# Loading layer 0's first input-projection weight block in two halves, with the tensor engine starting on the first half

A Trainium2 kernel in raw Bass, reviewed for correctness before it was run.

## The reference

~~~python
import math
import jax, jax.numpy as jnp
from jax import lax
import numpy as np
D_MODEL = 1024
BATCH = 1
SEQ = 256
DEPTH = 2
GRID_W = 64
CTX_LEN = 256
D_SSM = 512
SSM_GROUP = 16
N_SSM_GROUPS = D_SSM // SSM_GROUP
SSM_STATE = 64
D_CONV = 512
CONV_WIDTH = 31
CONV_PAD = CONV_WIDTH // 2
D_MIX = D_SSM + D_CONV
D_IN = D_SSM + 2 * D_CONV
D_FF = 2816
N_EXPERTS = 8
TOP_K = 2
D_FF_EXPERT = 2816
N_MOD = 6
EPS = 1e-6
DT_MIN = 1e-3
DT_MAX = 1e-1
kernel_name = "hybrid_s5_conformer_moe_dit"
def rmsnorm(x, g):
    x32 = x.astype(jnp.float32)
    y = x32 * lax.rsqrt(jnp.mean(x32 * x32, axis=-1, keepdims=True) + EPS)
    return (y * g.astype(jnp.float32)).astype(x.dtype)
def layernorm(x, g, b):
    x32 = x.astype(jnp.float32)
    mu = jnp.mean(x32, axis=-1, keepdims=True)
    xc = x32 - mu
    y = xc * lax.rsqrt(jnp.mean(xc * xc, axis=-1, keepdims=True) + EPS)
    return (y * g.astype(jnp.float32) + b.astype(jnp.float32)).astype(x.dtype)
def modulate(h, shift, scale):
    return h * (1 + scale) + shift
def s5_discretize(lam_re, lam_im, log_dt, b_re, b_im):
    lam = lax.complex(lam_re.astype(jnp.float32), lam_im.astype(jnp.float32))
    dt = jnp.exp(log_dt.astype(jnp.float32))[:, None]
    lam_bar = jnp.exp(lam * dt)
    b = lax.complex(b_re.astype(jnp.float32), b_im.astype(jnp.float32))
    b_bar = ((lam_bar - 1.0) / lam)[..., None] * b
    return lam_bar, b_bar
def diag_scan(lam_bar, bu, h0, reverse):
    if h0 is not None:
        idx = bu.shape[1] - 1 if reverse else 0
        bu = bu.at[:, idx].add(lam_bar * h0)
    a = jnp.broadcast_to(lam_bar, bu.shape)
    def combine(left, right):
        a_l, b_l = left
        a_r, b_r = right
        return a_l * a_r, a_r * b_l + b_r
    _, h = lax.associative_scan(combine, (a, bu), reverse=reverse, axis=1)
    return h
def s5_glu(y, d_skip, u, w_glu, b_glu, dtype):
    y = y + d_skip.astype(jnp.float32) * u.astype(jnp.float32)
    z = jax.nn.gelu(y)
    out = z * jax.nn.sigmoid(z @ w_glu.astype(jnp.float32) + b_glu.astype(jnp.float32))
    return out.astype(dtype)
def s5_bidirectional(u_lat, u_ctx, lam_re, lam_im, log_dt, b_re, b_im, c_re, c_im,
                     d_skip, w_glu, b_glu, need_ctx):
    dtype = u_lat.dtype
    def to_groups(u):
        return u.astype(jnp.float32).reshape(u.shape[0], u.shape[1], N_SSM_GROUPS, SSM_GROUP).astype(jnp.complex64)
    ug_lat, ug_ctx = to_groups(u_lat), to_groups(u_ctx)
    y_lat = jnp.zeros(u_lat.shape, jnp.float32)
    y_ctx = jnp.zeros(u_ctx.shape, jnp.float32)
    for direction in range(2):
        reverse = direction == 1
        lam_bar, b_bar = s5_discretize(lam_re[direction], lam_im[direction], log_dt[direction],
                                       b_re[direction], b_im[direction])
        cmat = lax.complex(c_re[direction].astype(jnp.float32), c_im[direction].astype(jnp.float32))
        s_ctx = diag_scan(lam_bar, jnp.einsum('blgh,gph->blgp', ug_ctx, b_bar), None, reverse)
        s_end = s_ctx[:, 0] if reverse else s_ctx[:, -1]
        s_lat = diag_scan(lam_bar, jnp.einsum('blgh,gph->blgp', ug_lat, b_bar), s_end, reverse)
        y_lat = y_lat + jnp.einsum('blgp,ghp->blgh', s_lat, cmat).real.reshape(u_lat.shape)
        if need_ctx:
            y_ctx = y_ctx + jnp.einsum('blgp,ghp->blgh', s_ctx, cmat).real.reshape(u_ctx.shape)
    out_lat = s5_glu(y_lat, d_skip, u_lat, w_glu, b_glu, dtype)
    out_ctx = s5_glu(y_ctx, d_skip, u_ctx, w_glu, b_glu, dtype) if need_ctx else None
    return out_lat, out_ctx
def conformer_conv(v, g, w_dw, b_dw, ln_g, ln_b):
    a = v * jax.nn.sigmoid(g)
    y = lax.conv_general_dilated(a, w_dw[:, None, :].astype(a.dtype), window_strides=(1,),
                                 padding=[(CONV_PAD, CONV_PAD)],
                                 dimension_numbers=('NWC', 'WIO', 'NWC'),
                                 feature_group_count=D_CONV) + b_dw
    return jax.nn.silu(layernorm(y, ln_g, ln_b))
def hybrid_mixer(a_lat, a_ctx, w_in, lam_re, lam_im, log_dt, b_re, b_im, c_re, c_im, d_skip,
                 w_glu, b_glu, conv_w, conv_b, ln_g, ln_b, w_out, need_ctx):
    p_lat = a_lat @ w_in
    p_ctx = a_ctx @ w_in
    s_lat, s_ctx = s5_bidirectional(p_lat[..., :D_SSM], p_ctx[..., :D_SSM], lam_re, lam_im, log_dt,
                                    b_re, b_im, c_re, c_im, d_skip, w_glu, b_glu, need_ctx)
    cv_lat = conformer_conv(p_lat[..., D_SSM:D_SSM + D_CONV], p_lat[..., D_SSM + D_CONV:],
                            conv_w, conv_b, ln_g, ln_b)
    y_lat = jnp.concatenate([s_lat, cv_lat], axis=-1) @ w_out
    if not need_ctx:
        return y_lat, None
    cv_ctx = conformer_conv(p_ctx[..., D_SSM:D_SSM + D_CONV], p_ctx[..., D_SSM + D_CONV:],
                            conv_w, conv_b, ln_g, ln_b)
    y_ctx = jnp.concatenate([s_ctx, cv_ctx], axis=-1) @ w_out
    return y_lat, y_ctx
def swiglu(h, w_gate, w_up, w_down):
    return (jax.nn.silu(h @ w_gate) * (h @ w_up)) @ w_down
def moe_swiglu(h, w_router, b_router, w_gate, w_up, w_down):
    logits = (h @ w_router).astype(jnp.float32) + b_router.astype(jnp.float32)
    top_v, top_i = lax.top_k(logits, TOP_K)
    top_w = jax.nn.softmax(top_v, axis=-1)
    gates = jnp.sum(jax.nn.one_hot(top_i, N_EXPERTS, dtype=jnp.float32) * top_w[..., None], axis=-2)
    gates = gates.astype(h.dtype)
    out = jnp.zeros(h.shape, h.dtype)
    for e in range(N_EXPERTS):
        out = out + gates[..., e:e + 1] * swiglu(h, w_gate[e], w_up[e], w_down[e])
    return out
def setup_inputs(seed: int = 0) -> dict:
    key = jax.random.key(seed)
    ks = iter(jax.random.split(key, 48))
    f32 = jnp.float32
    def nrm(shape, s):
        return s * jax.random.normal(next(ks), shape, f32)
    n_dense = (DEPTH + 1) // 2
    n_moe = DEPTH // 2
    G, P, H = N_SSM_GROUPS, SSM_STATE, SSM_GROUP
    return {
        "x": nrm((BATCH, SEQ, D_MODEL), 1.0),
        "c": nrm((BATCH, D_MODEL), 1.0),
        "ctx": nrm((BATCH, CTX_LEN, D_MODEL), 1.0),
        "c_ctx": nrm((D_MODEL,), 1.0),
        "w_ada": nrm((DEPTH, D_MODEL, N_MOD * D_MODEL), 0.5 * D_MODEL ** -0.5),
        "b_ada": nrm((DEPTH, N_MOD * D_MODEL), 0.02),
        "g_pre_mix": 1.0 + nrm((DEPTH, D_MODEL), 0.05),
        "g_post_mix": 1.0 + nrm((DEPTH, D_MODEL), 0.05),
        "g_pre_ffn": 1.0 + nrm((DEPTH, D_MODEL), 0.05),
        "g_post_ffn": 1.0 + nrm((DEPTH, D_MODEL), 0.05),
        "w_in": nrm((DEPTH, D_MODEL, D_IN), D_MODEL ** -0.5),
        "ssm_lam_re": -0.5 + nrm((DEPTH, 2, G, P), 0.01),
        "ssm_lam_im": jnp.pi * jnp.arange(P, dtype=f32) + nrm((DEPTH, 2, G, P), 0.01),
        "ssm_log_dt": jax.random.uniform(next(ks), (DEPTH, 2, G), f32, math.log(DT_MIN), math.log(DT_MAX)),
        "ssm_b_re": nrm((DEPTH, 2, G, P, H), (2 * H) ** -0.5),
        "ssm_b_im": nrm((DEPTH, 2, G, P, H), (2 * H) ** -0.5),
        "ssm_c_re": nrm((DEPTH, 2, G, H, P), (2 * P) ** -0.5),
        "ssm_c_im": nrm((DEPTH, 2, G, H, P), (2 * P) ** -0.5),
        "ssm_d": nrm((DEPTH, D_SSM), 1.0),
        "ssm_w_glu": nrm((DEPTH, D_SSM, D_SSM), D_SSM ** -0.5),
        "ssm_b_glu": nrm((DEPTH, D_SSM), 0.02),
        "conv_w": nrm((DEPTH, CONV_WIDTH, D_CONV), CONV_WIDTH ** -0.5),
        "conv_b": nrm((DEPTH, D_CONV), 0.02),
        "conv_ln_g": 1.0 + nrm((DEPTH, D_CONV), 0.05),
        "conv_ln_b": nrm((DEPTH, D_CONV), 0.02),
        "w_out": nrm((DEPTH, D_MIX, D_MODEL), D_MIX ** -0.5),
        "ffn_w_gate": nrm((n_dense, D_MODEL, D_FF), D_MODEL ** -0.5),
        "ffn_w_up": nrm((n_dense, D_MODEL, D_FF), D_MODEL ** -0.5),
        "ffn_w_down": nrm((n_dense, D_FF, D_MODEL), D_FF ** -0.5),
        "moe_w_router": nrm((n_moe, D_MODEL, N_EXPERTS), D_MODEL ** -0.5),
        "moe_b_router": nrm((n_moe, N_EXPERTS), 0.01),
        "moe_w_gate": nrm((n_moe, N_EXPERTS, D_MODEL, D_FF_EXPERT), D_MODEL ** -0.5),
        "moe_w_up": nrm((n_moe, N_EXPERTS, D_MODEL, D_FF_EXPERT), D_MODEL ** -0.5),
        "moe_w_down": nrm((n_moe, N_EXPERTS, D_FF_EXPERT, D_MODEL), D_FF_EXPERT ** -0.5),
    }
def reference(x, c, ctx, c_ctx, w_ada, b_ada, g_pre_mix, g_post_mix, g_pre_ffn, g_post_ffn, w_in,
              ssm_lam_re, ssm_lam_im, ssm_log_dt, ssm_b_re, ssm_b_im, ssm_c_re, ssm_c_im, ssm_d,
              ssm_w_glu, ssm_b_glu, conv_w, conv_b, conv_ln_g, conv_ln_b, w_out,
              ffn_w_gate, ffn_w_up, ffn_w_down, moe_w_router, moe_b_router, moe_w_gate, moe_w_up, moe_w_down):
    silu_c = jax.nn.silu(c)[:, None, :]
    silu_cc = jax.nn.silu(c_ctx)[None, None, :]
    h_lat, h_ctx = x, ctx
    for l in range(DEPTH):
        need_ctx = l < DEPTH - 1
        mod_lat = jnp.split(silu_c @ w_ada[l] + b_ada[l], N_MOD, axis=-1)
        mod_ctx = jnp.split(silu_cc @ w_ada[l] + b_ada[l], N_MOD, axis=-1)
        a_lat = modulate(rmsnorm(h_lat, g_pre_mix[l]), mod_lat[0], mod_lat[1])
        a_ctx = modulate(rmsnorm(h_ctx, g_pre_mix[l]), mod_ctx[0], mod_ctx[1])
        y_lat, y_ctx = hybrid_mixer(a_lat, a_ctx, w_in[l], ssm_lam_re[l], ssm_lam_im[l], ssm_log_dt[l],
                                    ssm_b_re[l], ssm_b_im[l], ssm_c_re[l], ssm_c_im[l], ssm_d[l],
                                    ssm_w_glu[l], ssm_b_glu[l], conv_w[l], conv_b[l], conv_ln_g[l],
                                    conv_ln_b[l], w_out[l], need_ctx)
        h_lat = h_lat + mod_lat[2] * rmsnorm(y_lat, g_post_mix[l])
        if need_ctx:
            h_ctx = h_ctx + mod_ctx[2] * rmsnorm(y_ctx, g_post_mix[l])
        f_lat = modulate(rmsnorm(h_lat, g_pre_ffn[l]), mod_lat[3], mod_lat[4])
        if l % 2 == 0:
            i = l // 2
            ffn = lambda h, i=i: swiglu(h, ffn_w_gate[i], ffn_w_up[i], ffn_w_down[i])
        else:
            i = l // 2
            ffn = lambda h, i=i: moe_swiglu(h, moe_w_router[i], moe_b_router[i], moe_w_gate[i],
                                            moe_w_up[i], moe_w_down[i])
        h_lat = h_lat + mod_lat[5] * rmsnorm(ffn(f_lat), g_post_ffn[l])
        if need_ctx:
            f_ctx = modulate(rmsnorm(h_ctx, g_pre_ffn[l]), mod_ctx[3], mod_ctx[4])
            h_ctx = h_ctx + mod_ctx[5] * rmsnorm(ffn(f_ctx), g_post_ffn[l])
    return h_lat
_drawn_inputs = setup_inputs
def setup_inputs(seed=0):
    import zlib
    import numpy as np
    out = dict(_drawn_inputs(seed))
    spreads = {}
    factors = {'ctx': 34.79,
     'c_ctx': 31.432,
     'ssm_lam_re': 39.102,
     'ssm_b_glu': 8.0,
     'conv_ln_b': 3.591,
     'moe_b_router': 4.301,
     'ssm_b_re': 3.178,
     'ssm_b_im': 3.179,
     'ssm_c_im': 3.546}
    for name, (base, spread) in spreads.items():
        noise = np.random.default_rng([zlib.crc32(name.encode()), seed]).standard_normal(out[name].shape)
        drawn = base * np.exp(spread * noise) if base else spread * noise
        out[name] = __import__('jax').numpy.asarray(drawn.astype(out[name].dtype))
    for name, factor in factors.items():
        out[name] = (out[name] * factor).astype(out[name].dtype)
    return out
~~~

## The kernel before

This version passed the check below.

Parts that the change does not touch are left out, as marked.

~~~python
from contextlib import ExitStack
import concourse.bass as bass
from concourse import mybir
ALU = mybir.AluOpType
ACT = mybir.ActivationFunctionType
AX_X = mybir.AxisListType.X
F32 = mybir.dt.float32
I32 = mybir.dt.int32
U32 = mybir.dt.uint32
P = 128
HP = 64
TWO_PI = 6.283185307179586
PI = 3.1415925
ROUND = 12582912.0
TWO_PI_HI = 6.28125
TWO_PI_MID = 0.0019350051879882812
TWO_PI_LO = 3.0199159819e-07
UNROUTED = 4096.0
def hybrid_backbone(nc, x, c, ctx_in, c_ctx, w_ada, b_ada, g_pre_mix, g_post_mix, g_pre_ffn, g_post_ffn, w_in,
                    lam_re, lam_im, log_dt, b_re, b_im, c_re, c_im, ssm_d, w_glu, b_glu, conv_w, conv_b,
                    ln_g, ln_b, w_out, ffn_gate, ffn_up, ffn_down, router_w, router_b, moe_gate, moe_up,
                    moe_down, out):
    _, S, D = x.shape
    T = 2 * S
    L = w_ada.shape[0]
    KC = D // P
    DS = ssm_d.shape[1]
    MC = DS // P
    G, NS, GH = b_re.shape[2:]
    Q = G // 2
    HQ = Q // 2
    CL = P // GH
    NJ = T // CL
    NB = 8
    CW = conv_w.shape[1]
    PAD = CW // 2
    FF = ffn_gate.shape[2]
    FN = FF // P
    NM = w_ada.shape[2] // P
    NE = router_w.shape[2]
    FE = moe_gate.shape[3]
    EPS = 1e-6
    LAT = slice(S, T)
    ALL = slice(0, T)
    assert (S, D, L, DS, G, NS, GH, FN) == (256, 1024, 2, 512, 32, 64, 16, 22) and FE == FF
    with ExitStack() as stack:
        sems = {}
        def sem(name):
            if name not in sems:
                sems[name] = stack.enter_context(nc.semaphore(name))
            return sems[name]
        def sb(name, shape, dt=F32):
            return stack.enter_context(nc.sbuf_tensor(name, shape, dt))
        hT = sb("hT", [P, KC, T])
        aT = sb("aT", [P, KC, T])
        SLOT = KC * 512
        ring = sb("ring", [P, 4 * SLOT])
        WORK = 18944
        work = sb("work", [P, WORK])
        apad = sb("apad", [P, MC, 2, S + 2 * PAD])
        ps = stack.enter_context(nc.psum_tensor("ps", [P, 8, 512], F32))
# ... lines 62 to 66 left out
        E = view(0, [2, 2, HQ, (CL + 1) * GH], "d r q x")
        Wst = view(4608, [2, 2, HQ, P], "d r q x")
        K = view(8704, [2, 2, 4, P], "f a q x")
# ... lines 70 to 74 left out
        X = view(14848, [2, 2, NB, HQ, NB], "d r i q b")
        T1 = view(14848, [G, 4, GH], "g i h")
        U = view(16896, [G, NJ], "g j")
        GO = view(16896, [MC, T], "m t")
# ... lines 79 to 93 left out
        NH = NE // 2
        NW = 1
        NM_ = NH - NW
        TP = P // 4
        TINY = NE - 1
        SLOTS = [P] * NW + [HP + TP] * NM_ + [HP] * NM_ + [TP]
        SLOT0 = [sum(SLOTS[0:r_]) for r_ in range(NE + 1)]
        NSLOTS = SLOT0[NE]
# ... lines 102 to 186 left out
        def table(l, h, qq, d):
            if qq == 0:
                return Fq[:, d]
            if h and l:
                v = apad[:, :, 0, 0:S] if d == 0 else aT[:, MC:KC, 0:S]
                return v.rearrange("p q (r x) -> p r q x", r=2)
# ... lines 193 to 198 left out
        ORDER = [0, PAD]
# ... lines 200 to 202 left out
        MT = MC - 1
        OWN_TAPS = [(16, 23), (10, 14)]
# ... lines 205 to 209 left out
        def cols(w, a, b, at=0):
            return at, w.shape[0] // P, b - a, w[:, a:b].rearrange("(k p) n -> p k n", p=P)
        FU = FN // 2
        FH = KC // 2
# ... lines 214 to 219 left out
        PRODUCTS = (1, 5, 2, 6, 3, 7, 4)
# ... lines 221 to 226 left out
        NU = 2 * D
        BLOCKS = 4
        steps, used, at = [], [], {}
        def add_block(l, u, b):
            at["ada", l, u, b] = len(steps)
            steps.append([(0, 2, NU, w_ada[l, 2 * P * b:2 * P * b + 2 * P, NU * u:NU * u + NU]
                           .rearrange("(k p) n -> p k n", p=P))])
# ... lines 234 to 237 left out
        UNITS = [(0, 0), (0, 1), (0, 2), (1, 0), (1, 1), (1, 2)]
        early = work[:, 0:2 * NU].rearrange("p (k n) -> p k n", k=2)
        add_unit(0, 0, BLOCKS - 1)
        for l in range(L):
            at["in", l] = len(steps)
            steps += [[cols(w_in[l], 512 * i, 512 * i + 512)] for i in range(3)]
            used += [(f"u_done{l}", 4), (f"vg_done{l}", MC), (f"vg_done{l}", MC)]
            if l == 0:
                for unit in UNITS[1:3]:
                    add_unit(*unit)
            else:
                add_unit(*UNITS[5])
            at["glu", l] = len(steps)
            steps += [[cols(w_glu[l], 0, DS)]]
            used += [(f"glu_done{l}", MC)]
            at["out", l] = len(steps)
            steps += [[cols(w_out[l], 512 * i, 512 * i + 512)] for i in range(2)]
            used += [(f"y_done{4 * l + 1}", 4 * i + 4) for i in range(2)]
            if l == 0:
                add_unit(*UNITS[3])
                for i in range(FU):
                    at["ffn", i] = len(steps)
                    steps.append([cols(w, FF // 2 * h + P * i, FF // 2 * h + P * i + P, 2048 * j + 1024 * h)
                                  for j, w in enumerate((ffn_gate[0], ffn_up[0])) for h in range(2)])
                    used.append(("ffn_p", 14 * i + 14))
                at["down"] = len(steps)
                steps += [[cols(ffn_down[0], P * i, P * i + P)] for i in range(KC)]
                used += [("y_done3", i + 1) for i in range(KC)]
                add_unit(*UNITS[4])
        grouped = {at["glu", l]: w_glu[l] for l in range(L)}
        grouped.update({at["out", l] + i: w_out[l][:, 512 * i:512 * i + 512] for l in range(L) for i in range(2)})
        landed = []
        per_slot = [0, 0, 0]
        for n, s in enumerate(steps):
            per_slot[n % 3] += 16 * (len(s) if n not in grouped else MC + (grouped[n].shape[0] > DS))
            landed.append(per_slot[n % 3])
        def by_group(w, axis):
            if axis == 0:
                return w.rearrange("(h q a c) n -> h a q c n", h=2, a=2, c=GH)
            return w.rearrange("p (h q a c) -> p h a q c", h=2, a=2, c=GH)
        def weights(n, i=0):
            a, k, w, _ = steps[n][i]
            return slot(n)[:, a:a + k * w].rearrange("p (k w) -> p k w", k=k)
        def sorted_glu(l):
            return slot(at["glu", l])[:, MC * DS:2 * MC * DS].rearrange("p (k w) -> p k w", k=MC)
        def norm_cols(n):
            return LAT if n > 4 else ALL
        def streams(cs):
            return [(1, LAT)] if cs == LAT else [(0, slice(0, S)), (1, LAT)]
        flat_pad = apad[:].rearrange("p m i t -> p (m i t)")[:, 0:2 * D]
        ftok = flat_pad.rearrange("p (i n) -> p i n", i=2)
        CHUNK = [(0, 1024), (1024, 1024), (2048, 768)]
        NC = len(CHUNK)
        PAIRS = [(1, 4), (0, 6), (2, 5), (3, TINY)]
        LAST = PAIRS[-1][0]
        items = [(r, c) for pair in PAIRS[:-1] for c in range(NC) for r in pair]
        items += [(r, c) for r in PAIRS[-1] for c in range(NC)]
        NI = len(items)
        ALONE = NI - NC
        SPREADS = 4 * NH + 4
        END = (5, 6, 0, 1)
        assert LAST >= NW
        def big(i):
            return items[i][0] < NH
        def heavy(i):
            return items[i][0] < NW
        def tiny(i):
            return items[i][0] == TINY
# ... lines 306 to 324 left out
        def hidden(i):
# ... lines 326 to 328 left out
            if tiny(i):
                return [(slice(0, TP * (w // 256)), 0, 0, 256)]
            if not big(i):
                return [(slice(0, P), 0, 0, w // 2)]
            if w == 1024:
                return [(slice(0, P), 0, 0, 768)]
            return [(slice(0, P), 0, 0, w // 2), (slice(0, TP * (w // 256)), 512, w // 2, 256)]
        NBUF = 12
# ... lines 337 to 350 left out
        EARLY = NBUF - 1
        LATE_FROM = 2 * EARLY
# ... lines 353 to 373 left out
        MOVED = KC + 4
# ... lines 375 to 377 left out
        W_BANKS = (2, 3, 4, 0)
        R_BANKS = (0, 1, 2, 3)
        ADA_BANK = {(0, 1): 5, (0, 2): 4, (1, 2): 5}
        def tables_k(queue, l, h, qq):
            n = 4 * l + 2 * h + qq
            R = R_of[qq]
            queue.wait_ge(sem("r_ready"), n + 1)
            if 2 * l + h:
                queue.wait_ge(sem("y_chunks"), 2 * (2 * l + h))
            for s in range(CL):
                row = slice(GH * s, GH * s + GH)
                queue.dma_start(K[row, qq, :, :, GH * s:P].rearrange("p a q x -> p (a q) x"),
                                R[row, 0, :, :, 0:P - GH * s].rearrange("p a q x -> p (a q) x")).then_inc(sem(f"k_in{qq}"), 16)
                if s:
                    queue.dma_start(K[row, qq, :, :, 0:GH * s].rearrange("p a q x -> p (a q) x"),
                                    R[row, 1, :, :, P - GH - GH * s:P - GH].rearrange("p a q x -> p (a q) x"))\
                        .then_inc(sem(f"k_in{qq}"), 16)
        block = stack.enter_context(nc.Block())
        @block.sync
        def _(sp):
            def load(n):
                if n >= 3:
                    name, count = used[n - 3]
                    sp.wait_ge(sem(name), count)
                if n in grouped:
                    src = by_group(grouped[n][0:DS], 0)
                    for k in range(MC):
                        sp.dma_start(weights(n)[:, k, :], src[k // 2, k % 2]).then_inc(sem(f"ring_in{n % 3}"), 16)
                    if grouped[n].shape[0] > DS:
                        sp.dma_start(weights(n)[:, MC:KC, :], grouped[n][DS:].rearrange("(k p) n -> p k n", p=P))\
                            .then_inc(sem(f"ring_in{n % 3}"), 16)
                    return
                for i, (_, _, _, src) in enumerate(steps[n]):
                    sp.dma_start(weights(n, i), src).then_inc(sem(f"ring_in{n % 3}"), 16)
            def load_b(l):
                for i, w in enumerate((b_re, b_im)):
                    for d in range(2):
                        for a in range(2):
                            sp.dma_start(Braw[HP * a:HP * a + HP, i, d].rearrange("p (q h) -> p q h", h=GH),
                                          w[l, d].rearrange("(q a) p h -> a p q h", a=2)[a]).then_inc(sem("b_in"), 16)
            r = sem("rows_in")
            sp.dma_start(rows_z[:, 2], lam_re.rearrange("l d (q a) p -> (l d q) (a p)", a=2)).then_inc(r, 16)
            sp.dma_start(rows_z[:, 3], lam_im.rearrange("l d (q a) p -> (l d q) (a p)", a=2)).then_inc(r, 16)
            sp.dma_start(load_dt, log_dt.rearrange("l d (q a) -> (l d q) a", a=2)).then_inc(r, 16)
            sp.dma_start(load_d, ssm_d.rearrange("l (g h) -> g l h", h=GH)).then_inc(r, 16)
            sp.dma_start(rows_v[96:96 + KC], c_ctx.rearrange("(c p) -> c p", p=P)).then_inc(r, 16)
            sp.dma_start(rows_v[96 + KC:96 + 2 * KC], c[0].rearrange("(c p) -> c p", p=P)).then_inc(r, 16)
            for i, src in enumerate((ctx_in, x)):
                sp.dma_start(xin[:, 2 * i:2 * i + 2, :], src[0].rearrange("(i p) n -> p i n", p=P)).then_inc(sem("x_in"), 16)
            def load_k(l, h):
                tables_k(sp, l, h, 1)
            k_after = {at["ada", 0, 1, 0]: [(0, 0)], at["glu", 0]: [(0, 1)], at["ada", 1, 2, 0]: [(1, 0)],
                       at["glu", 1]: [(1, 1)]}
            sp.wait_ge(sem("rows_in"), 16 * 13)
            sp.wait_ge(sem("more_rows_in"), 16 * 4)
            for n in range(len(steps)):
                load(n)
                if n == BLOCKS - 2:
                    sp.dma_start(early, w_ada[0, 2 * P * (BLOCKS - 1):2 * P * BLOCKS, 0:NU].rearrange("(k p) n -> p k n", p=P))\
                        .then_inc(sem("early_in"), 16)
                if n == at["in", 0]:
                    load_b(0)
                for part in k_after.get(n, ()):
                    load_k(*part)
                if n == at["down"] + 2:
                    sp.wait_ge(sem("ffn_p"), 14 * FU)
                    load_b(1)
            def experts(ph, by_rank):
                n, expert = ph * n_blocks, {}
                def load(n, i, src, paired=False):
                    m = n - ph * n_blocks
                    if m == LATE_FROM:
# ... lines 450 to 454 left out
                    order = "e (p k) n -> p (e k) n" if paired else "e (k p) n -> p (e k) n"
                    sp.dma_start(wblock(n)[:, :, 0:src.shape[2]], src.rearrange(order, p=P))\
                        .then_inc(sem(f"block_in{home(n)}"), 16)
                for i in range(NI):
                    r, c = items[i]
                    f0, w = CHUNK[c]
                    if r not in expert:
                        expert[r] = sp.value_load(by_rank[0:1, r:r + 1], min_val=0, max_val=NE - 1)
                    one = bass.ds(expert[r], 1)
# ... lines 464 to 492 left out
        def _(pool):
# ... lines 494 to 504 left out
            def load_c(l):
                for i, w in enumerate((c_re, c_im)):
                    for q in range(HQ):
                        src = w[l].rearrange("d (f q a) h p -> q a h (d f) p", f=2, a=2)[q]
                        for a in range(2):
                            pool.dma_start(Craw[GH * q:GH * q + GH, i, :, HP * a:HP * a + HP], src[a])\
                                .then_inc(sem("c_in"), 16)
            pool.affine_select(out=ident[:], in_=ident[:], compare_op=ALU.not_equal, fill=1.0, base=0,
# ... lines 513 to 531 left out
        def _(act):
            r = sem("rows_in")
            for row, w in ((0, g_pre_mix), (16, g_post_mix), (32, g_pre_ffn), (48, g_post_ffn), (64, b_glu), (72, conv_b)):
                k = L * w.shape[1] // P
                if w is b_glu:
                    src = w.rearrange("l (h q a c) -> a (l h) q c", h=2, a=2, c=GH)
                    for a in range(2):
                        act.dma_start(rows_v[row + a:row + k:2].rearrange("x (q c) -> x q c", c=GH), src[a]).then_inc(r, 16)
                else:
                    act.dma_start(rows_v[row:row + k], w.rearrange("l (c p) -> (l c) p", p=P)).then_inc(r, 16)
# ... lines 542 to 572 left out
            def copy_u(l, i):
                act.wait_ge(sem("u_turned"), 8 * l + i + 1)
                if i == 0:
                    act.wait_ge(sem("bb_ready"), l + 1)
                    act.wait_ge(sem("c_turned"), 2 * l + 2)
                src = ps[0:HP, i % 4, :].rearrange("p (g j b) -> p b g j", g=4, b=2)
                dst = U[:, 4 * i:4 * i + 4, :]
                if l:
                    src = ps[0:HP, i % 4, :].rearrange("p (s b i a) -> p a s b i", s=8, i=NB, a=2)
                    dst = dst.rearrange("p g (c i b) -> p (g c) b i", c=2, i=NB)
                else:
                    src = src.rearrange("p a g (b i) -> p a g b i", i=NB)
                    dst = dst.rearrange("p g (i b) -> p g b i", i=NB)
                act.activation(dst[0:HP], src[:, 0], ACT.Copy)
                act.activation(dst[HP:P], src[:, 1], ACT.Copy).then_inc(sem(f"u_copied{l}"), 1)
            def taps(l, m, k0, k1):
                for k in range(k0, k1):
# ... lines 590 to 599 left out
            def sort_glu(l, k):
                n = at["glu", l]
                act.wait_ge(sem(f"ring_in{n % 3}"), landed[n])
                dst = sorted_glu(l)[:, k, :].rearrange("p (h a q c) -> p h a q c", h=2, a=2, c=GH)
                for h in range(2):
                    last = act.activation(dst[:, h], by_group(weights(n)[:, k, :], 1)[:, h], ACT.Copy)
                last.then_inc(sem("glu_sorted"), 1)
            def last_taps(l):
# ... lines 608 to 610 left out
            def vg_sig(l, m):
                act.wait_ge(sem(f"vg_done{l}"), m + 1)
                g = ps[:, 4 + m, S:T] if l else ps[:, 5 + 2 * (m % 2), :]
                act.activation(apad[:, m, l:2, PAD:PAD + S], g.rearrange("p (i t) -> p i t", t=S), ACT.Sigmoid)\
                    .then_inc(sem("vg_sig"), 1)
            def norm(n, src, ready):
                cs = norm_cols(n)
                for k in range(KC):
                    i = KC * n + k
                    ready(k)
                    if i >= 2:
                        act.wait_ge(sem("sq_used"), i - 1)
                    act.activation(sq[:, i % 2, cs], src(k), ACT.Square, scale=D ** -0.5).then_inc(sem("sq_ready"), 1)
                root(n)
            def norm_projected(n, y):
# ... lines 626 to 636 left out
            def shift(n):
                l, i = n // 4, 3 * (n % 4 // 2)
                for k in range(KC):
                    for j, (s, cols_) in enumerate(streams(norm_cols(n))):
                        act.wait_ge(sem(f"scaled{n}"), k * len(streams(norm_cols(n))) + j + 1)
                        act.activation(aT[:, k, cols_], aT[:, k, cols_], ACT.Identity,
                                       bias=modT[:, l, KC * i + k, s:s + 1]).then_inc(sem(f"a_ready{n}"), 1)
# ... lines 644 to 651 left out
            for l in range(L):
# ... lines 653 to 660 left out
                def copy_x(h):
                    for i in range(4):
# ... lines 663 to 667 left out
                        if l:
                            o = o.rearrange("p i q (c b) -> p i (q c) b", c=2)
                            src = ps[:, i, :].rearrange("p (s i b) -> p i s b", s=2 * HQ, i=NB)
                        act.activation(o, src, ACT.Copy).then_inc(sem("x_states"), 1)
                def copy_r(h, qq, banks):
                    n = 4 * l + 2 * h + qq
# ... lines 674 to 754 left out
                for m in range(MC):
                    act.wait_ge(sem("centred"), MC * l + m + 1)
                    if m >= 2:
                        act.wait_ge(sem("ln_used"), MC * l + 2)
                    act.activation(sq[:, m % 2, lat], aT[:, MC + m, lat], ACT.Square, scale=DS ** -0.5).then_inc(sem("ln_sq"), 1)
                copy_yt(1, 1)
                gelu(1)
# ... lines 762 to 884 left out
        def _(pe):
            def mm(o, lhs, rhs, start=True, stop=True):
                return pe.matmul(o, lhs, rhs, start=start, stop=stop)
            def turn(o, i, n=P):
                return pe.transpose(o, i, ident[0:n, 0:n])
            def step_in(n):
                pe.wait_ge(sem(f"ring_in{n % 3}"), landed[n])
            pe.wait_ge(sem("consts"), 6)
            pe.wait_ge(sem("rows_in"), 16 * 13)
# ... lines 894 to 921 left out
            def turn_in(l, h, qq, banks):
# ... lines 923 to 926 left out
                for i in range(4):
                    if h and i == 3:
                        pe.wait_ge(sem(f"z_ready{l}"), 2)
                    for q in range(4):
# ... lines 931 to 959 left out
            def modulation(n, b, bank):
# ... lines 961 to 963 left out
                else:
                    step_in(n)
                    w = weights(n)
                w = w.rearrange("p k (m j r) -> p k j m r", j=4, r=32)
                for i in range(2):
                    for j in range(4):
                        last = mm(ps[32 * j:32 * j + 32, bank, :], sc[:, 2 * b + i, :], w[:, i, j],
                                  b == 0 and i == 0, b == BLOCKS - 1 and i == 1)
                last.then_inc(sem("ada_done"), 1)
            pe.wait_ge(sem("x_copied"), KC)
# ... lines 974 to 981 left out
            AFTER_TURN = [(0, 2, 3), (1, 2, 3)]
# ... lines 983 to 1006 left out
            def strassen_in():
                def make(b, n, lhs, rhs):
                    if b == 0 and n >= 4:
                        pe.wait_ge(sem("ffn_tokens"), {5: 1, 6: 2, 7: 3, 4: 4}[n])
                    if b:
# ... lines 1012 to 1014 left out
                    for k in range(FH):
                        if b == 0 and n <= 2:
                            pe.wait_ge(sem("a_ready2"), 2 * (k if n == 1 else FH + k) + 2)
                        last = mm(product(n), lhs(k), rhs(k), k == 0, k == FH - 1)
                    last.then_inc(sem("ffn_p"), 1)
                for b in range(2 * FU):
                    i, j = b // 2, b % 2
                    if j == 0:
                        step_in(at["ffn", i])
                    a1, a2 = weights(at["ffn", i], 2 * j), weights(at["ffn", i], 2 * j + 1)
                    s1, s2, s3, s4 = [Sums[:, j, n] for n in range(4)]
                    make(b, 1, lambda k: a1[:, k, :], lambda k: B_of[:, k, :, 0, :])
                    pe.wait_ge(sem("ffn_s"), 4 * b + 1)
                    make(b, 5, lambda k: s1[:, k, :], lambda k: T_of(1)[:, k])
                    make(b, 2, lambda k: a1[:, FH + k, :], lambda k: B_of[:, FH + k, :, 0, :])
                    pe.wait_ge(sem("ffn_s"), 4 * b + 4)
                    make(b, 6, lambda k: s2[:, k, :], lambda k: T_of(2)[:, k])
                    make(b, 3, lambda k: s4[:, k, :], lambda k: B_of[:, FH + k, :, 1, :])
                    make(b, 7, lambda k: s3[:, k, :], lambda k: T_of(3)[:, k])
                    make(b, 4, lambda k: a2[:, FH + k, :], lambda k: T_of(4)[:, k])
            def project(n, w_at, width, rhs, ready, ks, cs, between=None):
                for m in range(KC):
                    if m * P % width == 0:
                        step_in(w_at + m * P // width)
                    if m >= 4:
                        pe.wait_ge(sem(f"y_copied{n}"), m - 3)
                    w = weights(w_at + m * P // width)
                    for k in ks:
                        if m == 0:
                            ready(k)
                        last = mm(ps[:, m % 4, cs], w[:, k, m * P % width:m * P % width + P], rhs(k), k == ks[0], k == ks[-1])
                    last.then_inc(sem(f"y_done{n}"), 1)
                    if between and m == 2:
                        between()
            for l in range(L):
                lat = LAT if l else ALL
                n0 = 4 * l
                if l:
                    norm(n0)
                    for b in range(2, BLOCKS):
                        modulation(at["ada", 1, 1, b], b, 7)
                n_in = at["in", l]
                def project_u(i):
                    w = weights(n_in)
                    for k in range(KC):
                        if i == 0:
                            pe.wait_ge(sem(f"a_ready{n0}"), 2 * k + 2)
                        last = mm(ps[:, i, :], aT[:, k, i:T:4], w[:, k, :], k == 0, k == KC - 1)
                    last.then_inc(sem(f"u_done{l}"), 1)
                def turn_u(i):
                    if i < 4:
                        pe.wait_ge(sem("t1_copied"), 4 * l + 4)
                    else:
                        pe.wait_ge(sem(f"u_copied{l}"), i - 3)
                    for g in range(4):
                        last = turn(ps[0:HP, i % 4, P * g:P * g + P], T1[:, 4 * i + g].rearrange("p i h -> p (i h)"))
                    last.then_inc(sem("u_turned"), 1)
                def project_vg(m, parts=(0, 1)):
                    for i in parts:
                        step_in(n_in + 1 + i)
                        if l == 0 and m >= 2:
                            pe.wait_ge(sem("gated0"), m - 1)
                        w = weights(n_in + 1 + i)
                        o = ps[:, 4 + m, S * i:S * i + S] if l else ps[:, 4 + i + 2 * (m % 2), :]
                        for k in range(KC):
                            last = mm(o, w[:, k, P * m:P * m + P], aT[:, k, lat], k == 0, k == KC - 1)
                    if 1 in parts:
                        last.then_inc(sem(f"vg_done{l}"), 1)
                def states(h):
                    pe.wait_ge(sem(f"u_copied{l}"), 8)
                    pe.wait_ge(sem("w_copied"), 8 * (2 * l + h + 1))
                    for i in range(4):
                        for q in range(HQ):
                            for a in range(2):
                                last = mm(ps[HP * a:HP * a + HP, i, NJ * q:NJ * q + NJ],
                                          Wst[:, i // 2, i % 2, q, HP * a:HP * a + HP], U[:, 2 * (HQ * h + q) + a, :])
                        last.then_inc(sem("x_done"), 1)
                def outputs(h, between=None):
                    hh = 2 * l + h
                    for b in range(2):
# ... lines 1095 to 1097 left out
                    if l:
                        late = slice(NJ // 2, NJ)
                        for qi in range(4):
# ... lines 1101 to 1104 left out
                            for d in range(2):
                                lo = GH * (1 - d)
                                for r in range(2):
                                    for b, a, o in four:
                                        last = mm(o, Pst[rows[a], d, r, 4 * b + qi, late], E[rows[a], d, r, 4 * b + qi, lo:lo + P],
                                                  False, d == 1 and r == 1)
                            if qi % 2:
                                last.then_inc(sem("y_chunks"), 1)
                            if qi == 1 and between:
                                between()
                        return
                    for b in range(2):
                        for qi in range(4):
# ... lines 1118 to 1121 left out
                            for d in range(2):
                                lo = GH * (1 - d)
                                for r in range(2):
                                    for a in range(2):
                                        last = mm(o[a], Pst[rows[a], d, r, q, :], E[rows[a], d, r, q, lo:lo + P],
                                                  False, d == 1 and r == 1)
                        last.then_inc(sem("y_chunks"), 1)
                        if b == 0 and between:
                            between()
                def turn_y(h):
                    pe.wait_ge(sem("yt_copied"), 2 * (2 * l + h + 1))
                    n = HP if l else P
                    for t in range(CL):
                        last = turn(ps[0:n, t // 4, P * (t % 4):P * (t % 4) + P], yt[:, t, 0:n])
                    last.then_inc(sem("z_turned"), 1)
                def over_tiles(name, count, bank):
                    pe.wait_ge(sem(name), count)
                    mm(ps[:, bank, lat], ones[:], rstd[:, lat]).then_inc(sem("ln_sum"), 1)
                def second_half():
                    outputs(0)
                    turn_y(0)
                    turn_in(l, 1, 1, W_BANKS)
                    conv(l, 0, 0, 8)
                    turn_in(l, 1, 0, W_BANKS)
                    conv(l, 0, 8, 16)
                    pe.wait_ge(sem(f"z_ready{l}"), 2)
                    states(1)
                    conv(l, 0, 16, CW)
                    conv(l, 1, 0, 8)
                    pe.wait_ge(sem("x_states"), 8 * l + 8)
                    respond(l, 1, 0, R_BANKS)
                    conv(l, 1, 8, 24)
                    respond(l, 1, 1, R_BANKS)
                    conv(l, 1, 24, CW)
                    conv(l, 2, 0, 24)
                    pe.wait_ge(sem("p_ready"), 2 * l + 2)
                    conv(l, 2, 24, CW)
                    outputs(1, lambda: over_tiles("conv_summed", l + 1, 7))
                    over_tiles("ln_used", MC * (l + 1), 6)
                step_in(n_in)
                if l == 0:
                    for i in range(3):
                        project_u(i)
                    turn_c(0)
                    project_u(3)
                    for i in range(8):
                        turn_u(i)
                    project_vg(0, (0,))
                    pe.wait_ge(sem("u_copied0"), 8)
                    turn_in(l, 0, 0, range(0, 4))
                    project_vg(0, (1,))
                    turn_in(l, 0, 1, range(0, 4))
                    pe.wait_ge(sem("c_copied"), 2)
                    project_vg(1, (0,))
                    states(0)
                    project_vg(1, (1,))
                    pe.wait_ge(sem("x_states"), 4)
                    respond(l, 0, 0, range(0, 4))
                    project_vg(2, (0,))
                    respond(l, 0, 1, range(0, 4))
                    project_vg(2, (1,))
                    project_vg(3)
                else:
                    project_u(0)
                    project_u(1)
                    pe.wait_ge(sem("mod"), 5)
                    turn_in(l, 0, 0, range(4, 8))
                    project_u(2)
                    turn_in(l, 0, 1, range(4, 8))
                    project_u(3)
                    for i in range(4):
                        turn_u(i)
                    for i in range(4, 8):
# ... lines 1195 to 1266 left out
            def experts(ph):
# ... lines 1268 to 1271 left out
                for k in range(KC):
# ... lines 1273 to 1278 left out
                    for lo, hi in ((0, 512), (512, NSLOTS)):
                        for tt in range(2):
                            if k == 0 and lo == 0:
                                pe.wait_ge(sem("selected"), 2 * ph + tt + 1)
                            last = mm(ps[:, b + lo // 512, 0:hi - lo], ftok[:, tt, P * k:P * k + P], Sel[:, tt, lo:hi], tt == 0, tt == 1)
# ... lines 1284 to 1300 left out
                def project_in(n, i, bank, between):
# ... lines 1302 to 1309 left out
                    for d in range(KC // 2):
                        pe.wait_ge(sem(f"block_in{home(n)}"), landed_at[n])
                        if i == 0 and bank == 0:
                            pe.wait_ge(sem("moved"), MOVED * ph + max(5, 2 * d + 2))
                        b = wblock(n)
                        for j in range(2):
# ... lines 1316 to 1331 left out
                            else:
                                lhs = xg[:, k, SLOT0[r]:SLOT0[r] + HP]
                                for g in range(2):
                                    last = mm(ps[HP * g:HP * g + HP, bank, 0:w // 2], lhs,
                                              b[:, j, w // 2 * g:w // 2 * g + w // 2], k == 0, k == KC - 1)
                        if heavy(i) or not big(i):
                            last.then_inc(sem("block_used"), 1)
                        else:
# ... lines 1340 to 1343 left out
                def project_out(n, i):
                    (r, c), w = items[i], width(i)
                    pe.wait_ge(sem("h_copied"), t0 + turned[i])
                    if c == 0 and p0 + i // 6:
                        for g in range(2):
                            pe.wait_ge(sem(f"y_ready{g}"), 2 * (p0 + i // 6))
                    tiles, blocks = w // P, w // 256
                    def last_slots(n, d):
                        for t in (2 * d, 2 * d + 1):
                            for g in range(4):
                                last = mm(ps[TP * g:TP * g + TP, 6, 0:256], hTs[:, i % 2, 4 + t % 2, TP * (t // 2):TP * (t // 2) + TP],
                                          wblock(n)[:, t % 2, 256 * g:256 * g + 256], c == 0 and t == 0, c == NC - 1 and t == tiles - 1)
                        last.then_inc(sem("block_used"), 1)
                    for d in range(blocks):
                        pe.wait_ge(sem(f"block_in{home(n)}"), landed_at[n])
                        b = wblock(n)
                        for j in range(2):
                            t = 2 * d + j
                            first, end = c == 0 and t == 0, c == NC - 1 and t == tiles - 1
                            h, u = divmod(t, blocks)
                            if tiny(i):
# ... lines 1365 to 1457 left out
        def _(dve):
# ... lines 1459 to 1488 left out
            for l in range(L):
                for b, k in ((1, 0), (2, 1)):
                    src = ps[:, b, 256 * (b - 1):256 * (b - 1) + MC * L * CW].rearrange("p (m k) -> p m k", m=MC)
                    taken = slice(l * CW + k, (l + 1) * CW, 2)
                    dve.tensor_copy(cwT[:, 0:MT + 1 - k, taken], src[:, 0:MT + 1 - k, taken]).then_inc(sem("par"), 1)
                dve.tensor_copy(cwT[:, MT, l * CW + 1:(l + 1) * CW:2],
                                ps[:, 1, L * CW * MT + l * CW + 1:L * CW * MT + (l + 1) * CW:2]).then_inc(sem("par"), 1)
# ... lines 1496 to 1669 left out
            def toeplitz(l, h, qq):
                n = 4 * l + 2 * h + qq
                R = R_of[qq]
# ... lines 1673 to 1692 left out
            def add_back(n, y):
                norm(n)
                ss = streams(norm_cols(n))
                for k in range(KC):
# ... lines 1697 to 1699 left out
                    if k:
                        dve.wait_ge(sem(f"y_scaled{n}"), len(ss) * k)
                        cs = norm_cols(n)
                        tt_(hT[:, k - 1, cs], hT[:, k - 1, cs], y(k - 1, cs), ALU.add).then_inc(sem(f"h_ready{n}"), 1)
                dve.wait_ge(sem(f"y_scaled{n}"), len(ss) * KC)
                cs = norm_cols(n)
                tt_(hT[:, KC - 1, cs], hT[:, KC - 1, cs], y(KC - 1, cs), ALU.add).then_inc(sem(f"h_ready{n}"), 1)
# ... lines 1707 to 1797 left out
            for l in range(L):
# ... lines 1799 to 1909 left out
                if l == 0:
                    def weight_sums(b):
                        n, j = at["ffn", b // 2], b % 2
                        if j == 0:
                            dve.wait_ge(sem(f"ring_in{n % 3}"), landed[n])
                        if b >= 2:
                            dve.wait_ge(sem("ffn_p"), made(b - 2, 7))
# ... lines 1917 to 2144 left out
_INS = ["x", "c", "ctx", "c_ctx", "w_ada", "b_ada", "g_pre_mix", "g_post_mix", "g_pre_ffn", "g_post_ffn", "w_in",
# ... lines 2146 to 2148 left out
_OUTS = [((1, 256, 1024), "float32")]
def kernel(**inputs):
# ... lines 2151 to 2156 left out
    for name in _INS:
        a = _np.ascontiguousarray(inputs[name])
        arrays[f"in_{name}_dram"] = a
        args.append(nc.dram_tensor(f"in_{name}_dram", a.shape, _mybir.dt.from_np(a.dtype), kind="ExternalInput").ap())
    for i, (shape, dtype) in enumerate(_OUTS):
        dt = _mybir.dt.from_np(_np.dtype(dtype))
        args.append(nc.dram_tensor(f"out_{i}_dram", shape, dt, kind="ExternalOutput").ap())
# ... lines 2164 to 2168 left out
~~~

## The change

The first `w_in[0]` block, which feeds the `u` projection of layer 0, is fetched as two DMAs of four K-chunks each instead of one DMA of eight. The tensor engine waits for the first half, runs K-chunks 0 to 3 of `project_u(0)`, and waits for the full count only at `k == KC // 2`. The landing counts gain 16 for the additional transfer. The aim is to start the first projection matmuls earlier, while the rest of the block is still arriving.

~~~diff
--- before.py
+++ after.py
@@ -268,9 +268,9 @@
         grouped.update({at["out", l] + i: w_out[l][:, 512 * i:512 * i + 512] for l in range(L) for i in range(2)})
         landed = []
         per_slot = [0, 0, 0]
         for n, s in enumerate(steps):
-            per_slot[n % 3] += 16 * (len(s) if n not in grouped else MC + (grouped[n].shape[0] > DS))
+            per_slot[n % 3] += 16 * (2 if n == at["in", 0] else len(s) if n not in grouped else MC + (grouped[n].shape[0] > DS))
             landed.append(per_slot[n % 3])
         def by_group(w, axis):
             if axis == 0:
                 return w.rearrange("(h q a c) n -> h a q c n", h=2, a=2, c=GH)
@@ -407,8 +407,13 @@
                         sp.dma_start(weights(n)[:, MC:KC, :], grouped[n][DS:].rearrange("(k p) n -> p k n", p=P))\
                             .then_inc(sem(f"ring_in{n % 3}"), 16)
                     return
                 for i, (_, _, _, src) in enumerate(steps[n]):
+                    if n == at["in", 0]:
+                        for k in (0, KC // 2):
+                            sp.dma_start(weights(n)[:, k:k + KC // 2, :], src[:, k:k + KC // 2, :])\
+                                .then_inc(sem(f"ring_in{n % 3}"), 16)
+                        continue
                     sp.dma_start(weights(n, i), src).then_inc(sem(f"ring_in{n % 3}"), 16)
             def load_b(l):
                 for i, w in enumerate((b_re, b_im)):
                     for d in range(2):
@@ -1057,8 +1062,10 @@
                 def project_u(i):
                     w = weights(n_in)
                     for k in range(KC):
                         if i == 0:
+                            if l == 0 and k == KC // 2:
+                                step_in(n_in)
                             pe.wait_ge(sem(f"a_ready{n0}"), 2 * k + 2)
                         last = mm(ps[:, i, :], aT[:, k, i:T:4], w[:, k, :], k == 0, k == KC - 1)
                     last.then_inc(sem(f"u_done{l}"), 1)
                 def turn_u(i):
@@ -1157,9 +1164,12 @@
                     pe.wait_ge(sem("p_ready"), 2 * l + 2)
                     conv(l, 2, 24, CW)
                     outputs(1, lambda: over_tiles("conv_summed", l + 1, 7))
                     over_tiles("ln_used", MC * (l + 1), 6)
-                step_in(n_in)
+                if l == 0:
+                    pe.wait_ge(sem(f"ring_in{n_in % 3}"), landed[n_in] - 16)
+                else:
+                    step_in(n_in)
                 if l == 0:
                     for i in range(3):
                         project_u(i)
                     turn_c(0)
~~~

## The check

The check is the build for the chip, then a run in the instruction-level simulator with its race detector on. The run must end, and the outputs must be finite and agree with the reference within bounds. The ways it can end:

A. it passes
B. a data race: two accesses to the same memory (SBUF, PSUM or DRAM) that nothing orders, a PSUM bank conflict among them
C. a semaphore race: a wait that different increments can meet, or an increment or clear that is not ordered with a wait and can change what the wait sees
D. deadlock or hang: instructions wait on each other for ever, whether the build finds the cycle, the simulator stops, or the run times out
E. NaN or inf turns up in an output or on the way
F. wrong values: finite, but they differ from the reference by more than the check allows
G. a read of memory that was never written or still holds another tile's data, or an access out of bounds
H. the build refuses the kernel: no space, an operand or instruction that the hardware rules do not allow, or a check of the builder such as low-precision accumulation
I. the chip stops the program with an error

## The review, before the run

**Which semaphore and slot.** `add_unit(0, 0, BLOCKS - 1)` appears to place three ada blocks at n = 0, 1, 2, so `at["in", 0]` is 3, in slot 0 with semaphore `ring_in0`. Block 0 raises it to 16. The new `per_slot` expression adds 32 for n = 3, so `landed[3]` is 48. `load` issues exactly two DMAs of +16 each and then continues, so the total agrees. Later users of slot 0 read the same `landed` list, so their targets move with it.

**Reuse of the slot.** `load(3)` first waits on `used[0]`, the consumption of ada block 0. That work itself waited for `landed[0]`, so the semaphore stands at 16 and the old bytes are dead before either half is issued. Neither half starts early. The next load of the slot waits for `u_done0` at 4, which comes after the full wait.

**The partial wait, least trusted.** The PE now executes `pe.wait_ge(sem(f"ring_in{n_in % 3}"), landed[n_in] - 16)`, a wait for 32. Between 16 and 48 two DMAs are in flight on this one semaphore, and SP puts no wait between them.

The Trainium skill's DMA page says that each of the up to 16 engines posts its own +1. It adds that completion is not FIFO per issuing engine, and that two DMAs in flight on one semaphore can fill each other's count. Each half has 128 partitions as its outer dimension, so it spreads over 16 engines.

If eight engines finish both halves while the other eight have finished neither, the semaphore reads 16 + 16 = 32. The wait passes although half of the first transfer's engine shares are missing. The second DMA alone would also reach 32. The matmuls for k = 0 to 3 read `weights(n_in)[:, 0:4, :]`, which in those shares could still hold ada weights. Nothing else orders the first DMA before those reads, since `a_ready0` concerns only `aT`.

The visible old code avoids this pattern. Ring slots and expert buffers have separate semaphores (`ring_in{n % 3}`, `block_in{home(n)}`). Groups of DMAs on one semaphore are awaited at their total: `16 * 13` for `rows_in`, `landed[n]` for grouped loads. The new wait is the only visible one at an intermediate count with several DMAs outstanding. A detector that asks which increments satisfy a wait has an ambiguity here. A private semaphore for the first half would remove it.

If the simulator instead treats transfers of one queue as completing in order, the first half does land first, the values are right, and the version passes. That is the main alternative.

**Second half.** `step_in(n_in)` at `l == 0 and k == KC // 2` with i = 0 waits for 48 before k = 4 is read. `project_u(1)` to `project_u(3)` follow in PE program order, so they are covered. Layer 1 keeps its full `step_in`.

**Shapes.** `weights(n)` is [128, 8, 512] and `src` is the `p k n` view of `w_in`. Slices 0:4 and 4:8 match on both sides, cover every byte once and do not overlap. Nothing is left unwritten and the dtype stays float32.

**Deadlock.** SP issues both halves without waiting on the matmuls that consume them. The extra wait stands between matmuls where an `a_ready` wait already stood. No cycle appears.

**PSUM.** Banks, start and stop flags and accumulation order in `project_u` are unchanged. A wait inside the group does not alter accumulation.

**Numerics.** The K order and operands are the same. With the halves arriving in issue order the results are bit-identical, so wrong values or NaN would be a consequence of the race only.

**Build.** No new allocation is made and no new semaphore is created. The slices use ordinary access patterns.

Chances: A 0.23, B 0.07, C 0.65, D 0.01, E 0.005, F 0.015, G 0.01, H 0.005, I 0.005.
Forecast: C.

## The result

The version failed with a semaphore race.

~~~text
SemaphoreRace: PE (I-4999) waits for semaphore $103 ring_in0 >= 32, which can be met by SP (I-67) (incremented it to 32) and also by SP (I-68) (incremented it to 48): on hardware the wait may pass after either.
~~~

## The repair

A later version passed the same check. Against the failing version:

~~~diff
--- before.py
+++ after.py
@@ -263,19 +263,19 @@
                 at["down"] = len(steps)
                 steps += [[cols(ffn_down[0], P * i, P * i + P)] for i in range(KC)]
                 used += [("y_done3", i + 1) for i in range(KC)]
                 add_unit(*UNITS[4])
         grouped = {at["glu", l]: w_glu[l] for l in range(L)}
         grouped.update({at["out", l] + i: w_out[l][:, 512 * i:512 * i + 512] for l in range(L) for i in range(2)})
         landed = []
         per_slot = [0, 0, 0]
         for n, s in enumerate(steps):
-            per_slot[n % 3] += 16 * (2 if n == at["in", 0] else len(s) if n not in grouped else MC + (grouped[n].shape[0] > DS))
+            per_slot[n % 3] += 16 * (len(s) if n not in grouped else MC + (grouped[n].shape[0] > DS))
             landed.append(per_slot[n % 3])
         def by_group(w, axis):
             if axis == 0:
                 return w.rearrange("(h q a c) n -> h a q c n", h=2, a=2, c=GH)
             return w.rearrange("p (h q a c) -> p h a q c", h=2, a=2, c=GH)
         def weights(n, i=0):
             a, k, w, _ = steps[n][i]
             return slot(n)[:, a:a + k * w].rearrange("p (k w) -> p k w", k=k)
         def sorted_glu(l):
@@ -405,19 +405,19 @@
                         sp.dma_start(weights(n)[:, k, :], src[k // 2, k % 2]).then_inc(sem(f"ring_in{n % 3}"), 16)
                     if grouped[n].shape[0] > DS:
                         sp.dma_start(weights(n)[:, MC:KC, :], grouped[n][DS:].rearrange("(k p) n -> p k n", p=P))\
                             .then_inc(sem(f"ring_in{n % 3}"), 16)
                     return
                 for i, (_, _, _, src) in enumerate(steps[n]):
                     if n == at["in", 0]:
                         for k in (0, KC // 2):
                             sp.dma_start(weights(n)[:, k:k + KC // 2, :], src[:, k:k + KC // 2, :])\
-                                .then_inc(sem(f"ring_in{n % 3}"), 16)
+                                .then_inc(sem(f"ring_in{n % 3}" if k else "first_half_in"), 16)
                         continue
                     sp.dma_start(weights(n, i), src).then_inc(sem(f"ring_in{n % 3}"), 16)
             def load_b(l):
                 for i, w in enumerate((b_re, b_im)):
                     for d in range(2):
                         for a in range(2):
                             sp.dma_start(Braw[HP * a:HP * a + HP, i, d].rearrange("p (q h) -> p q h", h=GH),
                                           w[l, d].rearrange("(q a) p h -> a p q h", a=2)[a]).then_inc(sem("b_in"), 16)
             r = sem("rows_in")
@@ -1160,19 +1160,19 @@
                     conv(l, 1, 8, 24)
                     respond(l, 1, 1, R_BANKS)
                     conv(l, 1, 24, CW)
                     conv(l, 2, 0, 24)
                     pe.wait_ge(sem("p_ready"), 2 * l + 2)
                     conv(l, 2, 24, CW)
                     outputs(1, lambda: over_tiles("conv_summed", l + 1, 7))
                     over_tiles("ln_used", MC * (l + 1), 6)
                 if l == 0:
-                    pe.wait_ge(sem(f"ring_in{n_in % 3}"), landed[n_in] - 16)
+                    pe.wait_ge(sem("first_half_in"), 16)
                 else:
                     step_in(n_in)
                 if l == 0:
                     for i in range(3):
                         project_u(i)
                     turn_c(0)
                     project_u(3)
                     for i in range(8):
                         turn_u(i)
~~~

## Which parts matter

Each of these was run through the same check:

- only the part of the repair at lines 272 to 272 (from `per_slot[n % 3] += 16 * (2 if n == at["in", 0] else len(s) if n not in`) of the failing version: failed with a data race ("RaceCondition: Single-core race (core 0) / READ(ring) without proper synchronization with prior op WRITE(ring) that updates ring_in0 to 32, but this READ only waited on ring_in0 >= 16. The prior op is SDMA packets on HWDGE queue of SP (qSPDynamicHW) engines 0,1,2,3,4,5,6,7,8,9,10,11,12,13,14,15 (#12 on engine 0). / Prior Instruction I-67 :  SP DMACopy wait:S[ada_done]>=1 out=[dt.float32@ring_set:[[16384, 128], [512, 4], [1, 512]]] in=[dt.float32@in_w_in_dram_set:[[1536, 128], [196608, 4], [1, 512]]] queue=qSPDynamicHW mode=Copy oob_is_err=True cce_op=Alu")
- only the part of the repair at lines 414 to 414 (from `.then_inc(sem(f"ring_in{n % 3}"), 16)`) of the failing version: deadlocked ("DeadlockException: Deadlock detected! / simulate(): machine quiescent with 21 timeline(s) still parked — deadlock: /   core 0 I-15184: parked on SemWait { wait: SyncWait { sync_type: semaphore, id: 163, ant_name: Some("c_turned"), wait_mode: sem_ge_imm, wait_value: Some(1), wait_reg: None }, receive_overhead_ns: 7 }")
- only the part of the repair at lines 1169 to 1169 (from `pe.wait_ge(sem(f"ring_in{n_in % 3}"), landed[n_in] - 16)`) of the failing version: deadlocked ("DeadlockException: Deadlock detected! / simulate(): machine quiescent with 21 timeline(s) still parked — deadlock: /   core 0 I-15184: parked on SemWait { wait: SyncWait { sync_type: semaphore, id: 162, ant_name: Some("c_turned"), wait_mode: sem_ge_imm, wait_value: Some(1), wait_reg: None }, receive_overhead_ns: 7 }")
- the repair without its part at lines 272 to 272 (from `per_slot[n % 3] += 16 * (2 if n == at["in", 0] else len(s) if n not in`) of the failing version: deadlocked ("DeadlockException: Deadlock detected! / simulate(): machine quiescent with 21 timeline(s) still parked — deadlock: /   core 0 I-15184: parked on SemWait { wait: SyncWait { sync_type: semaphore, id: 163, ant_name: Some("c_turned"), wait_mode: sem_ge_imm, wait_value: Some(1), wait_reg: None }, receive_overhead_ns: 7 }")
- the repair without its part at lines 414 to 414 (from `.then_inc(sem(f"ring_in{n % 3}"), 16)`) of the failing version: deadlocked ("DeadlockException: Deadlock detected! / simulate(): machine quiescent with 21 timeline(s) still parked — deadlock: /   core 0 I-15184: parked on SemWait { wait: SyncWait { sync_type: semaphore, id: 162, ant_name: Some("c_turned"), wait_mode: sem_ge_imm, wait_value: Some(1), wait_reg: None }, receive_overhead_ns: 7 }")
- the repair without its part at lines 1169 to 1169 (from `pe.wait_ge(sem(f"ring_in{n_in % 3}"), landed[n_in] - 16)`) of the failing version: failed with a data race ("RaceCondition: Single-core race (core 0) / READ(ring) without proper synchronization with prior op WRITE(ring) that updates first_half_in to 16, but this READ only waited on first_half_in >= 0. The prior op is SDMA packets on HWDGE queue of SP (qSPDynamicHW) engines 0,1,2,3,4,5,6,7,8,9,10,11,12,13,14,15 (#12 on engine 0). / Prior Instruction I-67 :  SP DMACopy wait:S[ada_done]>=1 out=[dt.float32@ring_set:[[16384, 128], [512, 4], [1, 512]]] in=[dt.float32@in_w_in_dram_set:[[1536, 128], [196608, 4], [1, 512]]] queue=qSPDynamicHW mode=Copy oob_is_err=True c")

## Why

**The fault.** Two transfers that are in flight together increment one semaphore, and the tensor engine waits for a value between the two increments. The loader issues the halves back to back, each with

`.then_inc(sem(f"ring_in{n % 3}"), 16)`

and no wait stands between them. The consumer then waits with

`pe.wait_ge(sem(f"ring_in{n_in % 3}"), landed[n_in] - 16)`

**The arithmetic.** The message names `ring_in0`, so the block sits in slot 0. One earlier ada block in that slot contributes 16. The changed `per_slot` line adds 32, so `landed[n_in]` is 48 and the wait is for 32. The tool says that I-67 raised the semaphore to 32 and I-68 raised it to 48.

A later run prints I-67 as a copy from `w_in` into `ring` of four chunks of 512, on engines 0 to 15. That matches one half. I-68 takes the count from 32 to 48, which matches the other half.

The two increments are equal, so the number 32 does not say which transfer it stands for. It can be reached by the first half alone, or by a mixture of engine shares from both halves. The matmuls for K-chunks 0 to 3 need the first half only.

The later wait, `step_in(n_in)` at `k == KC // 2`, is sound. It asks for the total, and the total needs both halves.

**The repair.** Three lines change together.

- The first half now increments `first_half_in`, through `.then_inc(sem(f"ring_in{n % 3}" if k else "first_half_in"), 16)`.
- The tensor engine waits with `pe.wait_ge(sem("first_half_in"), 16)`. Only one DMA raises that semaphore, so 16 means that the half has landed.
- `per_slot` returns to its old form, because `ring_in0` again gains only 16 for this block. `landed[n_in]` is then 32, which `step_in` reaches when the second half lands.

This is a cure and not a silencing: each wait now has one set of increments that can meet it, and between them the two waits cover both halves.

**The part runs.** None of the three lines suffices alone, and none can be left out.

- With the count restored alone, the wait becomes 32 − 16 = 16, which the ada block had already met. The run failed with a data race against I-67, "only waited on ring_in0 >= 16".
- With the new semaphore in the loader but `landed` still 48, `ring_in0` stops at 32. In code order the tensor engine waits for 48 inside `project_u(0)`, before that call raises `u_done0`. The next load into slot 0 waits for `u_done0` at 4. The tensor engine therefore waits for an increment that SP withholds until the tensor engine goes on. The runs with line 414 alone, and with all but line 272, deadlocked.
- With the new wait but no increment to meet it, the tensor engine stops at `first_half_in`. Line 1169 alone, and all but line 414, deadlocked.
- With all but line 1169, the wait is for `ring_in0` at 16 again. The tool reported a data race, "only waited on first_half_in >= 0".

The deadlock messages print one of 21 parked timelines, a wait for `c_turned`. `turn_c(0)` follows the blocked `project_u` calls in code order, so that waiter fits as a consequence.

**What has nothing to do with it.** The slicing into halves, the `continue` and the wait at `k == KC // 2` stay unchanged in the passing version.

**Not settled.** No run shows whether the failing version would have computed wrong values. Waiting in SP for the first half before issuing the second is another possible repair (not run); it would give up the overlap of the two transfers.

## On a chip

Yes, it could: the Trainium skill's DMA page says that the engines serving one transfer post their increments independently, and that two DMAs in flight on one semaphore can let a wait pass before the earlier one has landed, seen on trn2 in a test program as partitions still reading stale. Here K-chunks 0 to 3 could then be multiplied with bytes of the earlier ada block, giving silently wrong sums. How often that would happen for this kernel is not shown.

## The review in hindsight

The forecast was right and the cause was named at the right line. The deciding step was to set the wait for 32 beside the two increments of 16 that follow a base of 16, and to note that, with eight engines done with both halves and eight with neither, "the semaphore reads 16 + 16 = 32." The later remark "The second DMA alone would also reach 32." goes too far for a chip. The halves have the same shape, I-67 used all 16 engines, and the Trainium skill's DMA page says that an engine's increment lands only after every earlier write from that engine. The mixture is the real hazard.

Another flaw lies in the alternative that carried most of the 0.23 for a pass: "If the simulator instead treats transfers of one queue as completing in order, the first half does land first, the values are right, and the version passes." In the run the increments did arrive in issue order, I-67 to 32 and then I-68 to 48, and the check still refused the wait. The message speaks of what may happen on hardware, so the simulated order could not acquit it.

The remark that "A private semaphore for the first half would remove it" was a sketch. The runs show that `landed` and the wait must change with the increment, since the repair fails when any one of the three lines is left out.

## What to carry to other kernels

When one DMA is split so that a consumer can start on the first piece, look for a wait at an intermediate count of a semaphore that several outstanding DMAs raise. Equal increments do not tell which transfer has landed, and issue order on one queue does not settle it. Give the early piece its own semaphore, or wait for the total, and in either case check which outstanding transfers can raise the semaphore before that wait. Then recount every target that included the moved increment: here a stale total deadlocked, and a total lowered alone let the wait pass on an older increment.
